# A change to a kernel

A Trainium2 kernel in Tile. Each change is traced through the code before it is run; then its result is given, and at the end why.

## The inputs

From the reference program:

~~~python
D_MODEL = 1024
BATCH = 1
SEQ = 256
DEPTH = 2
GRID_W = 64
CTX_LEN = 256
MIX_WIDTH = 2 * D_MODEL
SSD_WIDTH = D_MODEL
SSD_HEAD_DIM = 64
SSD_HEADS = SSD_WIDTH // SSD_HEAD_DIM
SSD_GROUPS = 2
SSD_HPG = SSD_HEADS // SSD_GROUPS
SSD_STATE = 128
SSD_CHUNK = 128
CONV_K = 3
CONV_CH = SSD_WIDTH + 2 * SSD_GROUPS * SSD_STATE
GLA_HEADS = 4
GLA_V_WIDTH = MIX_WIDTH - SSD_WIDTH
GLA_K_WIDTH = GLA_V_WIDTH // 2
GLA_DK = GLA_K_WIDTH // GLA_HEADS
GLA_DV = GLA_V_WIDTH // GLA_HEADS
GLA_GATE_RANK = 16
GLA_GATE_NORM = 16.0
GLA_CHUNK = 64
D_FF = 4 * D_MODEL
EPS = 1e-6
IN_COLS = (2 * SSD_WIDTH + 2 * SSD_GROUPS * SSD_STATE + 2 * SSD_HEADS
           + 2 * GLA_K_WIDTH + 2 * GLA_V_WIDTH + 2 * GLA_GATE_RANK)
kernel_name = 'hybrid_ssd_gla_prefix_dit_block'
_drawn_inputs = setup_inputs
def setup_inputs(seed: int = 0) -> dict:
    key = jax.random.key(seed)
    ks = jax.random.split(key, 24)
    D = D_MODEL
    f32 = jnp.float32
    def nrm(k, shape, scale):
        return jax.random.normal(k, shape, f32) * scale
    dt0 = jnp.exp(jax.random.uniform(ks[10], (DEPTH, 2, SSD_HEADS), f32)
                  * (math.log(0.1) - math.log(0.001)) + math.log(0.001))
    return {
        'x': nrm(ks[0], (BATCH, SEQ, D), 1.0),
        'c': nrm(ks[1], (BATCH, D), 1.0),
        'ctx': nrm(ks[2], (BATCH, CTX_LEN, D), 1.0),
        'c_ctx': nrm(ks[3], (D,), 1.0),
        'w_ada': nrm(ks[4], (DEPTH, D, 6 * D), 0.5 * D ** -0.5),
        'b_ada': nrm(ks[5], (DEPTH, 6 * D), 0.02),
        'norm1_g': 1.0 + nrm(ks[6], (DEPTH, D), 0.02),
        'w_in': nrm(ks[7], (DEPTH, D, IN_COLS), D ** -0.5),
        'conv_w': nrm(ks[8], (DEPTH, CONV_K, CONV_K, CONV_CH), 1.0 / CONV_K),
        'conv_b': nrm(ks[9], (DEPTH, CONV_CH), 0.02),
        'dt_bias': dt0 + jnp.log(-jnp.expm1(-dt0)),
        'a_log': jnp.log(jax.random.uniform(ks[11], (DEPTH, 2, SSD_HEADS), f32, minval=1.0, maxval=16.0)),
        'd_skip': 1.0 + nrm(ks[12], (DEPTH, 2, SSD_HEADS), 0.02),
        'ssd_norm_g': 1.0 + nrm(ks[13], (DEPTH, SSD_WIDTH), 0.02),
        'gla_w2': nrm(ks[14], (DEPTH, 2, GLA_GATE_RANK, GLA_K_WIDTH), GLA_GATE_RANK ** -0.5),
        'gla_b2': nrm(ks[15], (DEPTH, 2, GLA_K_WIDTH), 0.02),
        'gla_norm_g': 1.0 + nrm(ks[16], (DEPTH, GLA_DV), 0.02),
        'w_out': nrm(ks[17], (DEPTH, MIX_WIDTH, D), MIX_WIDTH ** -0.5),
        'norm2_g': 1.0 + nrm(ks[18], (DEPTH, D), 0.02),
        'w_ff1': nrm(ks[19], (DEPTH, D, D_FF), D ** -0.5),
        'w_ff2': nrm(ks[20], (DEPTH, D_FF, D), D_FF ** -0.5),
        'final_norm_g': 1.0 + nrm(ks[21], (D,), 0.02),
    }
def setup_inputs(seed=0):
    import zlib
    import numpy as np
    out = dict(_drawn_inputs(seed))
    spreads = {}
    factors = {'norm1_g': 4.978,
     'conv_b': 26.261,
     'd_skip': 200.0,
     'ssd_norm_g': 52.018,
     'gla_b2': 8.0,
     'gla_norm_g': 26.95,
     'norm2_g': 12.348,
     'final_norm_g': 20.732}
    for name, (base, spread) in spreads.items():
        noise = np.random.default_rng([zlib.crc32(name.encode()), seed]).standard_normal(out[name].shape)
        drawn = base * np.exp(spread * noise) if base else spread * noise
        out[name] = __import__('jax').numpy.asarray(drawn.astype(out[name].dtype))
    for name, factor in factors.items():
        out[name] = (out[name] * factor).astype(out[name].dtype)
    return out
~~~

## The kernel

This version passes the check below. Parts that the changes do not touch are left out, as marked.

~~~python
from contextlib import ExitStack
import concourse.bass as bass
import concourse.tile as tile
from concourse import mybir
from concourse.masks import make_identity
from concourse._compat import with_exitstack
F32 = mybir.dt.float32
BF16 = mybir.dt.bfloat16
F32R = mybir.dt.float32r
I32 = mybir.dt.int32
AF = mybir.ActivationFunctionType
ALU = mybir.AluOpType
PSUM = bass.MemoryType.PSUM
P = 128
D = 1024
KD = D // P
T = 512
EPS = 1e-6
C_Z, C_X, C_B, C_C, C_DT, C_Q, C_K, C_V, C_R, C_GA = (
    0, 1024, 2048, 2304, 2560, 2592, 3104, 3616, 4640, 5664)
@with_exitstack
def hybrid_kernel(ctx, tc, x, c, ctx_in, c_ctx, w_ada, b_ada, norm1_g, w_in, conv_w, conv_b,
# ... lines 23 to 25 left out
    V, S, G, PE = nc.vector, nc.scalar, nc.gpsimd, nc.tensor
    cp = ctx.enter_context(tc.tile_pool(name="cp", bufs=1))
    wp = ctx.enter_context(tc.tile_pool(name="wp", bufs=3))
    acc = ctx.enter_context(tc.tile_pool(name="acc", bufs=4, space=PSUM))
    spp = ctx.enter_context(tc.tile_pool(name="spp", bufs=4, space=PSUM))
    AHEAD = 700
    uid = [0]
    pool = [None]
    def nm(s):
        uid[0] += 1
        return f"{s}{uid[0]}"
    def spt():
        return spp.tile([P, 512], F32, tag="sp", name=nm("sp"))
    def act_(o, i, f, **kw):
        return S.activation(o, i, f, **kw)
    ident = cp.tile([P, P], F32, name="ident")
    make_identity(nc, ident)
    ones = cp.tile([P, 1], F32, name="ones")
    V.memset(ones, 1.0)
    mle_i = cp.tile([P, P], I32, name="mle_i")
    mge_i = cp.tile([P, P], I32, name="mge_i")
    mle = cp.tile([P, P], F32, name="mle")
    mge = cp.tile([P, P], F32, name="mge")
    for t_, sgn in ((mle_i, 1), (mle, 1), (mge_i, -1), (mge, -1)):
        G.memset(t_, 1)
        G.affine_select(t_, t_, pattern=[[sgn, P]], compare_op=ALU.is_ge, fill=0.0, base=0,
                        channel_multiplier=-sgn)
    m128 = cp.tile([P, 513], BF16, name="m128")
    m64 = cp.tile([P, 513], BF16, name="m64")
    for t_, s_ in ((m128, 128), (m64, 64)):
        V.memset(t_, 1.0)
        V.memset(t_[:, 0:513:s_], 0.0)
    sel = cp.tile([P, 48], F32R, name="sel")
    V.tensor_tensor(sel, ident[:, 0:48], ident[:, 64:112], op=ALU.add)
    comb = cp.tile([P, 2], F32, name="comb")
# ... lines 61 to 63 left out
    hT = cp.tile([P, KD, T], F32, name="hT")
    mods = [cp.tile([P, 48, 2], F32, name=f"mod{l}") for l in range(2)]
    gc1 = [cp.tile([P, KD, 2], F32, name=f"gc1_{l}") for l in range(2)]
    gc2 = [cp.tile([P, KD, 2], F32, name=f"gc2_{l}") for l in range(2)]
    cs = cp.tile([P, KD, 32], F32, name="cs")
    dtb = [cp.tile([48, 1], F32, name=f"dtb{l}") for l in range(2)]
    acol = [cp.tile([48, 1], F32, name=f"acol{l}") for l in range(2)]
    dsk = [cp.tile([P, 16], F32, name=f"dsk{l}") for l in range(2)]
    pA = cp.tile([P, P], F32, name="pA")
    pB = [cp.tile([P, 108], F32, name=f"pB{l}") for l in range(2)]
    pD = cp.tile([P, 84], F32, name="pD")
    with tc.tile_pool(name="st", bufs=1) as st:
        rD = st.tile([84, P], F32, name="rD")
# ... lines 77 to 85 left out
        for i in range(4):
            xt = st.tile([P, D], F32, name=f"xr{i}")
# ... lines 88 to 90 left out
        rA = st.tile([P, P], F32, name="rA")
# ... lines 92 to 94 left out
        rB = [st.tile([108, P], F32, name=f"rB{l}") for l in range(2)]
        for l in range(2):
            ld(rB[l], conv_w[l].rearrange("a b (f p) -> (a b f) p", p=P))
        dr = st.tile([P, 2, 2, 16], F32, name="dr")
        ld(dr, d_skip.unsqueeze(0).to_broadcast([P, 2, 2, 16]))
        for l in range(2):
# ... lines 101 to 107 left out
            V.tensor_scalar_mul(acol[l], acol[l], -1.0)
        def cols(dst, rows, n):
            ps = spt()
            PE.transpose(ps[:, 0:n], rows[0:n], ident[0:n, 0:n])
            V.tensor_copy(dst, ps[:, 0:n])
# ... lines 113 to 124 left out
    def bada(l, f):
        return pA[:, l * 48 + f:l * 48 + f + 1]
    cb_col = lambda l, f: pD[:, 16 + l * 12 + f:17 + l * 12 + f]
    sn_col = lambda l, f: pD[:, 40 + l * 8 + f:41 + l * 8 + f]
    b2_col = lambda l, d, h: pD[:, 56 + (l * 2 + d) * 4 + h:57 + (l * 2 + d) * 4 + h]
    fin_col = lambda f: pD[:, 72 + f:73 + f]
    gn_col = lambda l, f: pD[:, 80 + l * 2 + f:81 + l * 2 + f]
    cw_col = lambda l, ky, kx, f: pB[l][:, (ky * 3 + kx) * 12 + f:(ky * 3 + kx) * 12 + f + 1]
    def wraw(src, nk, ncol):
        raw = wp.tile([P, nk, ncol], F32, tag="wraw", name=nm("wr"))
        nc.sync.dma_start(raw, src.rearrange("(k p) c -> p k c", p=P))
        return raw
    def wsplit(raw, nk, ncol):
        hi = wp.tile([P, nk, ncol], F32R, tag="whi", name=nm("wh"))
        lo = wp.tile([P, nk, ncol], F32R, tag="wlo", name=nm("wl"))
        act_(hi, raw, AF.Copy)
        V.tensor_tensor(lo, raw, hi.bitcast(F32), op=ALU.subtract)
        return hi, lo
    def wblock(src, nk, ncol):
        with tc.high_priority(offset=AHEAD):
            return wsplit(wraw(src, nk, ncol), nk, ncol)
    def mm3(ps, a, b, start, stop):
        PE.matmul(ps, lhsT=a[0], rhs=b[0], start=start, stop=False)
        PE.matmul(ps, lhsT=a[0], rhs=b[1], start=False, stop=False)
        PE.matmul(ps, lhsT=a[1], rhs=b[0], start=False, stop=stop)
    def ada(l, blocks, rb=1):
        for b in blocks:
            ps = spt()
            for half in range(8 // rb):
                raw = pool[0].tile([P, rb, 512], F32, tag="t" if rb == 1 else "wada", name=nm("wa"))
                nc.sync.dma_start(raw, w_ada[l, half * rb * P:(half + 1) * rb * P, b * 512:b * 512 + 512]
                                  .rearrange("(k p) c -> p k c", p=P))
                for kk in range(rb):
                    k = half * rb + kk
                    j = k % 4
                    PE.matmul(ps[32 * j:32 * j + 32, :], lhsT=cs[:, k, :], rhs=raw[:, kk, :],
                              start=k < 4, stop=k >= 4, tile_position=(0, 32 * j))
            part = pool[0].tile([P, 512], F32, tag="t", name=nm("ada"))
            act_(part, ps, AF.Copy)
            p2 = spt()
            for i in range(4):
                PE.matmul(p2[:, 2 * i:2 * i + 2], lhsT=part[:, i * P:(i + 1) * P], rhs=comb,
                          start=True, stop=True)
            V.tensor_tensor(mods[l][:, b * 4:b * 4 + 4, :],
                            p2[:, 0:8].rearrange("p (a b) -> p a b", b=2),
                            pA[:, l * 48 + b * 4:l * 48 + b * 4 + 4].unsqueeze(2).to_broadcast([P, 4, 2]),
                            op=ALU.add)
    def gains(l, which):
        gc = (gc1, gc2)[which][l]
        s0 = 8 + 24 * which
        g0 = 96 + 16 * which + 8 * l
        V.scalar_tensor_tensor(gc, mods[l][:, s0:s0 + 8, :], 1.0,
                               pA[:, g0:g0 + 8].unsqueeze(2).to_broadcast([P, KD, 2]),
                               op0=ALU.add, op1=ALU.mult)
        return gc
    def rsqrt(src, n, mean, eps=EPS):
        v = cp.tile([P, n], F32, tag=f"rsv{n}", name=nm("rsv"), bufs=3)
        y = cp.tile([P, n], F32, tag=f"rsy{n}", name=nm("rsy"), bufs=3)
        t_ = cp.tile([P, n], F32, tag=f"rst{n}", name=nm("rst"), bufs=3)
        V.tensor_scalar(v, src, mean, eps, op0=ALU.mult, op1=ALU.add)
        act_(t_, v, AF.Ln)
        act_(y, t_, AF.Exp, scale=-0.5)
        V.tensor_tensor(t_, y, y, op=ALU.mult)
        V.tensor_tensor(t_, t_, v, op=ALU.mult)
        V.tensor_scalar(t_, t_, -0.5, 1.5, op0=ALU.mult, op1=ALU.add)
        V.tensor_tensor(y, y, t_, op=ALU.mult)
        return y
    def rms_stats(t0):
        n = (T - t0) // P
        ss = spt()
        for f in range(KD):
            sq = pool[0].tile([P, T], F32, tag="t", name=nm("sq"))
            act_(sq[:, t0:T], hT[:, f, t0:T], AF.Square)
            for i in range(n):
                PE.matmul(ss[:, i:i + 1], lhsT=sq[:, t0 + i * P:t0 + (i + 1) * P], rhs=ones,
                          start=f == 0 and i == 0, stop=f == KD - 1 and i == n - 1)
        return rsqrt(ss[:, 0:n], n, 1.0 / D)
    def segs(t0):
        return [(0, 256, 1), (256, 512, 0)] if t0 == 0 else [(256, 512, 0)]
    def norm_u(l, which, t0):
        y = rms_stats(t0)
        n = (T - t0) // P
        gc = gains(l, which)
        bc = spt()
        for i in range(n):
            PE.matmul(bc[:, t0 + i * P:t0 + (i + 1) * P], lhsT=y[:, i:i + 1].to_broadcast([P, P]),
                      rhs=ident, start=True, stop=True)
        u = []
        for f in range(KD):
            uh = pool[0].tile([P, T], F32R, tag="t", name=nm("uh"))
            ul = pool[0].tile([P, T], F32R, tag="t", name=nm("ul"))
            t_ = pool[0].tile([P, T], F32, tag="t", name=nm("nt"))
            V.tensor_tensor(t_[:, t0:T], hT[:, f, t0:T], bc[:, t0:T], op=ALU.mult)
            for a, b, v in segs(t0):
                V.tensor_scalar(t_[:, a:b], t_[:, a:b], gc[:, f, v:v + 1],
                                mods[l][:, 24 * which + f, v:v + 1], op0=ALU.mult, op1=ALU.add)
            act_(uh[:, t0:T], t_[:, t0:T], AF.Copy)
            V.tensor_tensor(ul[:, t0:T], t_[:, t0:T], uh[:, t0:T].bitcast(F32), op=ALU.subtract)
            u.append((uh, ul))
        return u
    def usl(u, k, a, b):
        return (u[k][0][:, a:b], u[k][1][:, a:b])
    def wsl(w, k, a, b):
        return (w[0][:, k, a:b], w[1][:, k, a:b])
    def proj_fm(w, u, c0, n, t0, evac, nk=KD):
        ncol = 256 if n % 256 == 0 else 128
        bk = 1024 // ncol
        for b in range(n // ncol):
            cc = c0 + b * ncol
            ws = [wblock(w[i * bk * P:(i + 1) * bk * P, cc:cc + ncol], bk, ncol) for i in range(nk // bk)]
            for f in range(ncol // P):
                ps = acc.tile([P, T], F32, tag="acc", name=nm("acc"))
                for k in range(nk):
                    mm3(ps[:, t0:T], wsl(ws[k // bk], k % bk, f * P, (f + 1) * P), usl(u, k, t0, T),
                        k == 0, k == nk - 1)
                with tc.high_priority(offset=AHEAD):
                    evac(b * (ncol // P) + f, ps)
    def proj_fk(w, u, c0, t0, evac, f0=0):
        pss = [acc.tile([P, T], F32, tag="acc", name=nm("acc")) for _ in range(4)]
        for b in range(4):
            wb = wblock(w[b * 2 * P:(b + 1) * 2 * P, c0:c0 + 512], 2, 512)
            for kk in range(2):
                k = b * 2 + kk
                for f in range(4):
                    mm3(pss[f][:, t0:T], wsl(wb, kk, f * P, (f + 1) * P), usl(u, k, t0, T), k == 0, k == KD - 1)
        for f in range(4):
            with tc.high_priority(offset=AHEAD):
                evac(f0 + f, pss[f])
    def proj_tm(w, u, c0, t0, evac):
        tl = list(range(t0 // P, 4))
        pss = {i: acc.tile([P, T], F32, tag="acc", name=nm("acc")) for i in tl}
        for b in range(4):
            wb = wblock(w[b * 2 * P:(b + 1) * 2 * P, c0:c0 + 512], 2, 512)
            for i in tl:
                for kk in range(2):
                    k = b * 2 + kk
                    mm3(pss[i], usl(u, k, i * P, (i + 1) * P), wsl(wb, kk, 0, 512), k == 0, k == KD - 1)
        for i in tl:
            with tc.high_priority(offset=AHEAD):
                evac(i, pss[i])
    def small(l, u):
        wv = w_in[l].rearrange("(k p) c -> p k c", p=P)
        w2 = mp.tile([112, 512], F32, tag="w2", name=nm("w2"), bufs=1)
        ps = acc.tile([P, T], F32, tag="acc", name=nm("acc"))
        for b in range(2):
            raw = wp.tile([P, 4, 112], F32, tag="wraw", name=nm("wr"))
# ... lines 271 to 281 left out
        ga = mp.tile([112, T], F32, tag="ga", name=nm("ga"), bufs=1)
        act_(ga[64:112], ps[64:112], AF.Copy)
        sA = mp.tile([112, T], F32, tag="t", name=nm("sA"))
        sB = mp.tile([112, T], F32, tag="t", name=nm("sB"))
        t1 = mp.tile([48, T], F32, tag="t", name=nm("t1"))
        t2 = mp.tile([48, T], F32, tag="t", name=nm("t2"))
        ahl = mp.tile([112, T], F32R, tag="ahl", name=nm("ahl"), bufs=1)
# ... lines 289 to 292 left out
        act_(t2, t2, AF.Exp, scale=-1.0)
        act_(t2, t2, AF.Ln, bias=1.0)
        V.scalar_tensor_tensor(t1, t1, 0.0, t2, op0=ALU.max, op1=ALU.add)
# ... lines 296 to 311 left out
        for s_ in (sA, sB):
# ... lines 313 to 315 left out
            tm = mp.tile([P, 4, 112], F32, tag=f"tm{len(tms)}", name=nm("tm"), bufs=1)
            act_(tm, pt[:, 0:448].rearrange("p (i r) -> p i r", r=112), AF.Copy)
            tms.append(tm)
        naf = mp.tile([P, 4, 16], F32, tag="naf", name=nm("naf"), bufs=1)
        V.tensor_scalar_mul(naf, tms[0][:, :, 0:16], -1.0)
        decs = []
        for d in range(2):
            pd = spt()
            row = P - 1 if d == 0 else 0
            for i in range(4):
                PE.matmul(pd[:, i * 16:i * 16 + 16], lhsT=ident[:, row:row + 1].to_broadcast([P, P]),
                          rhs=tms[1][:, i, 32 * d:32 * d + 16], start=True, stop=True)
            dec = mp.tile([P, 4, 16], F32, tag=f"dec{d}", name=nm("dec"), bufs=1)
            V.tensor_copy(dec, pd[:, 0:64].rearrange("p (i r) -> p i r", r=16))
            decs.append(dec)
        return dict(ga=ga, w2=w2, ahl=ahl, tm1=tms[0], naf=naf, tm2=tms[1], dec=decs)
    def mt(n="t"):
        return mp.tile([P, T], F32, tag="t", name=nm(n))
    def conv(l, f, ps, t0, dst):
        a = mt("cv")
        act_(a[:, t0:T], ps[:, t0:T], AF.Identity, bias=cb_col(l, f), scale=cw_col(l, 1, 1, f))
        if t0 == 0:
            for kx, o0, i0 in ((0, 1, 0), (2, 0, 1)):
                V.scalar_tensor_tensor(a[:, o0:o0 + 255], ps[:, i0:i0 + 255], cw_col(l, 1, kx, f),
                                       a[:, o0:o0 + 255], op0=ALU.mult, op1=ALU.add)
        a3 = a[:, 256:512].rearrange("p (y x) -> p y x", x=64)
        p3 = ps[:, 256:512].rearrange("p (y x) -> p y x", x=64)
        for ky in range(3):
            for kx in range(3):
                if ky == 1 and kx == 1:
                    continue
                y0, y1 = max(0, 1 - ky), min(4, 5 - ky)
                x0, x1 = max(0, 1 - kx), min(64, 65 - kx)
                V.scalar_tensor_tensor(a3[:, y0:y1, x0:x1],
                                       p3[:, y0 + ky - 1:y1 + ky - 1, x0 + kx - 1:x1 + kx - 1],
                                       cw_col(l, ky, kx, f), a3[:, y0:y1, x0:x1],
                                       op0=ALU.mult, op1=ALU.add)
        act_(dst[:, t0:T], a[:, t0:T], AF.Silu)
    def bcast(ap, n):
        return ap.unsqueeze(2).to_broadcast([ap.shape[0], ap.shape[1], n])
    def to_tok(src, dst):
        ps = spt()
        for i in range(4):
            PE.transpose(ps[:, i * P:(i + 1) * P], src[:, i * P:(i + 1) * P], ident)
        act_(dst, ps.rearrange("p (i c) -> p i c", c=P), AF.Copy)
    def to_heads(slabs, tl, gcol):
        t0 = tl[0] * P
        ps = spt()
        for i in tl:
            PE.transpose(ps[:, i * P:(i + 1) * P], slabs(i), ident)
        hh = mp.tile([P, T], F32R, tag="t", name=nm("hh"))
        hl = mp.tile([P, T], F32R, tag="t", name=nm("hl"))
        act_(hh[:, t0:T], ps[:, t0:T], AF.Copy, scale=gcol)
        V.scalar_tensor_tensor(hl[:, t0:T], ps[:, t0:T], gcol, hh[:, t0:T].bitcast(F32),
                               op0=ALU.mult, op1=ALU.subtract)
        return hh, hl
    def ssd_in(l, g, u, t0, after=None):
        r = {}
        xt = mp.tile([P, 4, 512], F32, tag="A", bufs=NA, name=nm("xt"))
        r["x"] = xt
        def evX(f, ps):
            sx = mt("sx")
            conv(l, g * 4 + f, ps, 0, sx)
            to_tok(sx, xt[:, :, f * P:(f + 1) * P])
        if after is not None:
            proj_fk(w_in[l], u, C_X + g * 512, 0, evX)
            r["sm"] = after()
        else:
            proj_fm(w_in[l], u, C_X + g * 512, 512, 0, evX)
        r["B"] = mt("BT")
        r["C"] = mt("CT")
        bt = mt("Bt").rearrange("p (i c) -> p i c", c=P)
        r["Bt"] = bt
        def evB(f, ps):
            conv(l, 8 + g, ps, 0, r["B"])
            to_tok(r["B"], bt)
        proj_fm(w_in[l], u, C_B + g * P, P, 0, evB)
        proj_fm(w_in[l], u, C_C + g * P, P, t0, lambda f, ps: conv(l, 10 + g, ps, t0, r["C"]))
        zt = mp.tile([P, 4, 512], F32, tag="A", bufs=NA, name=nm("zt"))
        r["z"] = zt
        proj_tm(w_in[l], u, C_Z + g * 512, t0, lambda i, ps: act_(zt[:, i, :], ps, AF.Silu))
        return r
    def ssd_scan(l, g, r, sm, t0):
        tl = list(range(t0 // P, 4))
        n = len(tl)
        BT, CT, Bt, xt, zt = r["B"], r["C"], r["Bt"], r["x"], r["z"]
        tm1, tm2, dec, ahl, naf = sm["tm1"], sm["tm2"], sm["dec"], sm["ahl"], sm["naf"]
        x4 = xt.rearrange("p i (h q) -> p i h q", q=64)
        y = mp.tile([P, 4, 512], F32, tag="A", bufs=NA, name=nm("y"))
        H = {}
        for d, order in ((0, (0, 1, 2, 3)), (1, (1, 0, 3, 2))):
            prev = None
            hst = mp.tile([P, 3, 512], F32, tag="A", bufs=NA, name=nm("H"))
            for idx, i in enumerate(order):
                H[d, i] = prev
                if idx == 3:
                    break
                xw = mt("xw")
                V.tensor_tensor(xw.rearrange("p (h q) -> p h q", q=64), x4[:, i],
                                bcast(tm2[:, i, 64 + 32 * d + 8 * g:72 + 32 * d + 8 * g], 64), op=ALU.mult)
                ps = spt()
                PE.matmul(ps, lhsT=Bt[:, i, :], rhs=xw, start=True, stop=True)
                nh = hst[:, idx]
                if prev is None:
                    act_(nh, ps, AF.Copy)
                else:
                    V.tensor_tensor(nh.rearrange("p (h q) -> p h q", q=64),
                                    prev.rearrange("p (h q) -> p h q", q=64),
# ... lines 424 to 429 left out
        for i in tl:
            for d in range(2):
                if H[d, i] is None:
                    continue
                ps = spt()
                PE.matmul(ps, lhsT=CT[:, i * P:(i + 1) * P], rhs=H[d, i], start=True, stop=True)
                e = bcast(tm2[:, i, 32 * d + 8 * g:32 * d + 8 * g + 8], 64)
                t_ = mt("yo")
                V.tensor_tensor(t_.rearrange("p (h q) -> p h q", q=64),
                                ps.rearrange("p (h q) -> p h q", q=64), e, op=ALU.mult)
                V.tensor_tensor(y[:, i], y[:, i], t_, op=ALU.add)
        pc = spt()
        for i in tl:
            PE.matmul(pc[:, i * P:(i + 1) * P], lhsT=BT[:, i * P:(i + 1) * P], rhs=CT[:, i * P:(i + 1) * P],
                      start=True, stop=True)
        cbf, cbb = mt("cbf"), mt("cbb")
        def v3(t_):
            return t_[:, t0:T].rearrange("p (i t) -> p i t", t=P)
        for dst, m in ((cbf, mle), (cbb, mge)):
            V.tensor_tensor(v3(dst), v3(pc), m.unsqueeze(1).to_broadcast([P, n, P]), op=ALU.mult)
        for hp in range(4):
            py = spt()
            for hh in range(2):
                hg = g * 8 + hp * 2 + hh
                gm = mt("gm")
                w = mt("w")
                for d in range(2):
                    pa = spt()
                    rr = 32 * d + hg
                    PE.matmul(pa[:, t0:T], lhsT=sel[0:112, rr:rr + 1].to_broadcast([112, P]),
                              rhs=ahl[:, t0:T], start=True, stop=True)
                    if d == 0:
                        for i in tl:
                            sl = slice(i * P, (i + 1) * P)
                            act_(gm[:, sl], pa[:, sl], AF.Identity, bias=naf[:, i, hg:hg + 1])
                    else:
                        for i in tl:
                            sl = slice(i * P, (i + 1) * P)
                            V.scalar_tensor_tensor(gm[:, sl], pa[:, sl], tm1[:, i, rr:rr + 1], gm[:, sl],
                                                   op0=ALU.subtract, op1=ALU.min)
                act_(gm[:, t0:T], gm[:, t0:T], AF.Exp)
                for i in tl:
                    sl = slice(i * P, (i + 1) * P)
                    act_(w[:, sl], cbf[:, sl], AF.Copy, scale=tm1[:, i, 64 + hg:65 + hg])
                    V.scalar_tensor_tensor(w[:, sl], cbb[:, sl], tm1[:, i, 96 + hg:97 + hg], w[:, sl],
                                           op0=ALU.mult, op1=ALU.add)
                V.tensor_tensor(w[:, t0:T], w[:, t0:T], gm[:, t0:T], op=ALU.mult)
                for i in tl:
                    PE.matmul(py[:, i * P + hh * 64:i * P + hh * 64 + 64], lhsT=w[:, i * P:(i + 1) * P],
# ... lines 479 to 481 left out
        ss = cp.tile([P, 4], F32, tag="ss", name=nm("ss"), bufs=2)
        for i in tl:
            V.tensor_tensor(y[:, i], y[:, i], zt[:, i], op=ALU.mult)
            act_(mt("sq"), y[:, i], AF.Square, accum_out=ss[:, i:i + 1])
        rs = rsqrt(ss[:, tl[0]:4], n, 1.0 / 512)
        for i in tl:
            V.tensor_scalar(y[:, i], y[:, i], rs[:, i - tl[0]:i - tl[0] + 1], None, op0=ALU.mult)
        return [to_heads(lambda i: y[:, i, f * P:(f + 1) * P], tl, sn_col(l, g * 4 + f)) for f in range(4)]
    def gla_in(l, p, u, t0):
        r = {"q": [], "k": []}
        def ev(key, t0_):
            def f_(f, ps):
                t_ = mt(key)
                act_(t_[:, t0_:T], ps[:, t0_:T], AF.Copy)
                r[key].append(t_)
            return f_
        proj_fm(w_in[l], u, C_K + p * 256, 256, 0, ev("k", 0))
        proj_fm(w_in[l], u, C_Q + p * 256, 256, t0, ev("q", t0))
        vt = mp.tile([P, 4, 512], F32, tag="A", bufs=NA, name=nm("vt"))
        rt = mp.tile([P, 4, 512], F32, tag="A", bufs=NA, name=nm("rt"))
        proj_tm(w_in[l], u, C_V + p * 512, 0, lambda i, ps: act_(vt[:, i, :], ps, AF.Copy))
        proj_tm(w_in[l], u, C_R + p * 512, t0, lambda i, ps: act_(rt[:, i, :], ps, AF.Silu))
        r["v"], r["r"] = vt, rt
        return r
    def gla_head(l, h, r, sm, t0):
        hh = h % 2
# ... lines 508 to 510 left out
        q, k, vt, rt = r["q"][hh], r["k"][hh], r["v"], r["r"]
        vsl = lambda i: vt[:, i, hh * 256:hh * 256 + 256]
        ql, kl, dc = [], [], []
        def v4(t_):
            return t_.rearrange("p (i s t) -> p i s t", s=2, t=64)
        for d in range(2):
            pg = spt()
            PE.matmul(pg, lhsT=sm["w2"][64 + 32 * d:80 + 32 * d, h * P:(h + 1) * P],
                      rhs=sm["ga"][64 + 32 * d:80 + 32 * d, :], start=True, stop=True)
            t1, t2 = mt("g1"), mt("g2")
            b2 = b2_col(l, d, h)
            V.tensor_scalar(t1, pg, b2, 0.0, op0=ALU.add, op1=ALU.min)
            act_(t2, pg, AF.Abs, bias=b2)
            act_(t2, t2, AF.Exp, scale=-1.0)
            act_(t2, t2, AF.Ln, bias=1.0)
            V.tensor_tensor(t1, t1, t2, op=ALU.subtract)
            if d == 0:
                V.tensor_tensor_scan(t2, m64[:, 0:T], t1, 0.0, op0=ALU.mult, op1=ALU.add)
            else:
                V.tensor_tensor_scan(t2[:, ::-1], m64[:, 1:T + 1][:, ::-1], t1[:, ::-1], 0.0,
                                     op0=ALU.mult, op1=ALU.add)
            act_(t1, t2, AF.Exp, scale=1.0 / 16)
            act_(t2, t2, AF.Exp, scale=-1.0 / 16)
            dd = mp.tile([P, 4, 2], F32, tag="dd", name=nm("dd"), bufs=4)
            e4 = v4(t1)
            V.tensor_copy(dd, e4[:, :, :, 63 if d == 0 else 0])
            qk = mp.tile([P, 2, 4, 3, 64], F32, tag="A", bufs=NA, name=nm("qk"))
            qq, kk = qk[:, 0], qk[:, 1]
            for s in range(2):
                V.scalar_tensor_tensor(qq[:, i0:4, 2 * s, :], v4(q)[:, i0:4, s], float(P) ** -0.5,
                                       e4[:, i0:4, s], op0=ALU.mult, op1=ALU.mult)
            V.tensor_tensor(kk[:, :, 0:3:2, :], v4(k), v4(t2), op=ALU.mult)
            first, second = (0, 1) if d == 0 else (1, 0)
            V.tensor_tensor(qq[:, i0:4, 1, :], qq[:, i0:4, 2 * second, :],
                            bcast(dd[:, i0:4, first], 64), op=ALU.mult)
# ... lines 546 to 550 left out
        sst = mp.tile([P, 2, 3, 256], F32, tag="A", bufs=NA, name=nm("St"))
        for d, order in ((0, (0, 1, 2, 3)), (1, (1, 0, 3, 2))):
            ko = 64 if d == 0 else 0
            pk = spt()
            km = mt("km")
            o3 = order[:3]
            for i in o3:
                PE.transpose(pk[:, i * P:(i + 1) * P], kl[d][:, i, ko:ko + P], ident)
            lo_, hi_ = min(o3) * P, (max(o3) + 1) * P
            if d == 0:
                act_(km[:, lo_:hi_], pk[:, lo_:hi_], AF.Copy)
            else:
                act_(km[:, 0:256], pk[:, 0:256], AF.Copy)
                act_(km[:, 384:512], pk[:, 384:512], AF.Copy)
            prev = None
            first, second = (0, 1) if d == 0 else (1, 0)
            for idx, i in enumerate(order):
                St[d, i] = prev
                if idx == 3:
                    break
                ps = spt()
                PE.matmul(ps[:, 0:256], lhsT=km[:, i * P:(i + 1) * P], rhs=vsl(i), start=True, stop=True)
                ns = sst[:, d, idx]
                d1 = dc[d][:, i, first:first + 1]
                d2 = dc[d][:, i, second:second + 1]
                if prev is None:
                    act_(ns, ps[:, 0:256], AF.Copy, scale=d2)
                else:
                    V.scalar_tensor_tensor(ns, prev, d1, ps[:, 0:256], op0=ALU.mult, op1=ALU.add)
                    V.tensor_scalar(ns, ns, d2, None, op0=ALU.mult)
                prev = ns
        att = []
        for d in range(2):
            pa = spt()
            for i in tl:
                for s in range(2):
                    PE.matmul(pa[64 * s:64 * s + 64, i * P:(i + 1) * P], lhsT=kl[d][:, i, 128 * s:128 * s + 64],
                              rhs=ql[d][:, i, 64 * s:64 * s + P], start=True, stop=True,
                              tile_position=(0, 64 * s))
            at = mt("at")
            G.memset(at, 0.0)
            m = mle_i if d == 0 else mge_i
            V.copy_predicated(at[:, t0:T].rearrange("p (i t) -> p i t", t=P),
                              m.unsqueeze(1).to_broadcast([P, n, P]),
                              pa[:, t0:T].rearrange("p (i t) -> p i t", t=P))
            att.append(at)
        V.tensor_tensor(att[0][:, t0:T], att[0][:, t0:T], att[1][:, t0:T], op=ALU.add)
        ss = cp.tile([P, 4], F32, tag="ss", name=nm("ss"), bufs=2)
        pos = {}
        for i in tl:
            if i % 2 == 0:
                po = spt()
            p_ = po[:, (i % 2) * 256:(i % 2) * 256 + 256]
            pos[i] = p_
            ops = [(att[0][:, i * P:(i + 1) * P], vsl(i))]
            for d in range(2):
                if St[d, i] is not None:
                    ops.append((ql[d][:, i, 64 * d:64 * d + P], St[d, i]))
            for j, (a, b) in enumerate(ops):
                PE.matmul(p_, lhsT=a, rhs=b, start=j == 0, stop=j == len(ops) - 1)
            act_(mt("sq")[:, 0:256], p_, AF.Square, accum_out=ss[:, i:i + 1])
        rs = rsqrt(ss[:, i0:4], n, 1.0 / 256)
        ozs = {}
        for i in tl:
            if i % 2 == 0:
                ozs[i] = mp.tile([P, 2, 256], F32, tag="t", name=nm("oz"))
                ozs[i + 1] = ozs[i]
            V.scalar_tensor_tensor(ozs[i][:, i % 2], pos[i], rs[:, i - i0:i - i0 + 1], rt[:, i, hh * 256:hh * 256 + 256],
                                   op0=ALU.mult, op1=ALU.mult)
        return [to_heads(lambda i: ozs[i][:, i % 2, f * P:(f + 1) * P], tl, gn_col(l, f)) for f in range(2)]
    def add_res(l, which, t0):
        def ev(f, ps):
            for a, b, v in segs(t0):
                V.scalar_tensor_tensor(hT[:, f, a:b], ps[:, a:b], mods[l][:, 16 + 24 * which + f, v:v + 1],
                                       hT[:, f, a:b], op0=ALU.mult, op1=ALU.add)
        return ev
    def out_part(l, row0, hd, t0):
        proj_fm(w_out[l, row0:row0 + 512], hd, 0, D, t0, add_res(l, 0, t0), nk=4)
    def ff(l, u, t0, hook):
        for qt in range(4):
            hid = []
            def ev(f, ps):
                hh = fp.tile([P, T], F32R, tag="t", name=nm("fh"))
                hl = fp.tile([P, T], F32R, tag="t", name=nm("fl"))
                t_ = fp.tile([P, T], F32, tag="t", name=nm("ft"))
                act_(t_[:, t0:T], ps[:, t0:T], AF.Relu)
                act_(hh[:, t0:T], t_[:, t0:T], AF.Square)
                V.tensor_tensor(t_[:, t0:T], t_[:, t0:T], t_[:, t0:T], op=ALU.mult)
                V.tensor_tensor(hl[:, t0:T], t_[:, t0:T], hh[:, t0:T].bitcast(F32), op=ALU.subtract)
                hid.append((hh, hl))
            if qt == 0:
                proj_fk(w_ff1[l], u, 0, t0, ev)
                proj_fm(w_ff1[l], u, 512, 512, t0, ev)
            else:
                proj_fm(w_ff1[l], u, qt * 1024, 1024, t0, ev)
            hook(qt)
            proj_fm(w_ff2[l, qt * 1024:(qt + 1) * 1024], hid, 0, D, t0, add_res(l, 1, t0))
    NA, NT = 7, 39
    with tc.tile_pool(name="sa", bufs=6, reuse_waits="tile") as sa:
        pool[0] = sa
        ada(0, range(0, 4), 4)
    for l in range(2):
        t0 = 0 if l == 0 else 256
        with tc.tile_pool(name=f"mp{l}", bufs=NT, reuse_waits="tile") as mp:
            pool[0] = mp
            u = norm_u(l, 0, 0)
            s0 = ssd_in(l, 0, u, t0, lambda: small(l, u))
            sm = s0["sm"]
            if l == 0:
                ada(0, (4, 5))
            hs0 = ssd_scan(l, 0, s0, sm, t0)
            s1 = ssd_in(l, 1, u, t0)
            out_part(l, 0, hs0, t0)
            hs1 = ssd_scan(l, 1, s1, sm, t0)
            g0 = gla_in(l, 0, u, t0)
            if l == 0:
                ada(0, range(6, 9))
            hg0 = gla_head(l, 0, g0, sm, t0) + gla_head(l, 1, g0, sm, t0)
            g1 = gla_in(l, 1, u, t0)
            if l == 0:
                ada(0, range(9, 12))
            hg1 = gla_head(l, 2, g1, sm, t0) + gla_head(l, 3, g1, sm, t0)
            out_part(l, 512, hs1, t0)
            out_part(l, 1024, hg0, t0)
            out_part(l, 1536, hg1, t0)
        with tc.tile_pool(name=f"fp{l}", bufs=54, reuse_waits="tile") as fp:
            pool[0] = fp
            u = norm_u(l, 1, t0)
            ff(l, u, t0, (lambda qt: ada(1, range(qt * 3, qt * 3 + 3))) if l == 0 else (lambda qt: None))
    with tc.tile_pool(name="op", bufs=4, reuse_waits="tile") as op:
        pool[0] = op
        pts = []
        for i in range(2):
            for b in range(2):
                pts.append((i, b, acc.tile([P, T], F32, tag="acc", name=nm("acc"))))
        for f in range(KD):
            V.tensor_scalar(hT[:, f, 0:256], hT[:, f, 256:T], fin_col(f), None, op0=ALU.mult)
            for i, b, ps in pts:
                if f // 4 == b:
                    PE.transpose(ps[:, f % 4 * P:f % 4 * P + P], hT[:, f, i * P:(i + 1) * P], ident)
        y = rms_stats(256)
        for i, b, ps in pts:
            ot = op.tile([P, 512], F32, tag="ot", name=nm("ot"))
# ... lines 694 to 698 left out
_INS = ['x', 'c', 'ctx', 'c_ctx', 'w_ada', 'b_ada', 'norm1_g', 'w_in', 'conv_w', 'conv_b', 'dt_bias', 'a_log',
        'd_skip', 'ssd_norm_g', 'gla_w2', 'gla_b2', 'gla_norm_g', 'w_out', 'norm2_g', 'w_ff1', 'w_ff2',
        'final_norm_g']
_OUTS = [((1, 256, 1024), 'float32')]
def kernel(**inputs):
# ... lines 704 to 710 left out
    for name in _INS:
        a = _np.ascontiguousarray(inputs[name])
        arrays[f"in_{name}_dram"] = a
        args.append(nc.dram_tensor(f"in_{name}_dram", a.shape, _mybir.dt.from_np(a.dtype), kind="ExternalInput").ap())
    for i, (shape, dtype) in enumerate(_OUTS):
        dt = _mybir.dt.from_np(_np.dtype(dtype))
        args.append(nc.dram_tensor(f"out_{i}_dram", shape, dt, kind="ExternalOutput").ap())
# ... lines 718 to 723 left out
~~~

## The check

Each version is built for the chip and then run in the instruction-level simulator with its race detector on. The run must end, and the outputs must be finite and agree with the reference within bounds. A version can fail by a data race, a semaphore race, a deadlock, NaN or inf, wrong values, a read of memory that it has not written, or a refusal by the build. The simulator fills memory that was never written with NaN and refuses most reads of bytes that still belong to an earlier tile. Tile gives a tile its slot at its first write; tiles of one tag take their slots in the order in which the code first writes them, while other ready work may be reordered; a deadlock over slots is found when the kernel is built. The race detector takes semaphore waits and drains, with what follows from them, as order. Queue order serves between TensorE's matmuls and transposes, except in the row-tile case below; on another engine it does not order a compute instruction's write after an earlier compute instruction's read, whatever the distance. It also counts as data races, when nothing orders them, two engines on one PSUM bank and 32-partition quadrant, reads included; two matmuls from different row tiles of one tiling mode into one bank and quadrant; and two Pool instructions in which different Q7 cores both read or both write the same 16 partitions, the cores being counted from each operand's start partition. A wait on an engine's compute instruction covers its earlier compute instructions. Most reads of SBUF or PSUM bytes last written under another tensor's name are refused, padding included.

## Change 1, to the kernel above

~~~diff
--- before.py
+++ after.py
@@ -140,26 +140,34 @@
         act_(hi, raw, AF.Copy)
         V.tensor_tensor(lo, raw, hi.bitcast(F32), op=ALU.subtract)
         return hi, lo
+    fill = []
+    nblk = [0]
     def wblock(src, nk, ncol):
+        nblk[0] += 1
+        if fill and nblk[0] % 4 == 0:
+            ada(*fill.pop(0))
         with tc.high_priority(offset=AHEAD):
             return wsplit(wraw(src, nk, ncol), nk, ncol)
     def mm3(ps, a, b, start, stop):
         PE.matmul(ps, lhsT=a[0], rhs=b[0], start=start, stop=False)
         PE.matmul(ps, lhsT=a[0], rhs=b[1], start=False, stop=False)
         PE.matmul(ps, lhsT=a[1], rhs=b[0], start=False, stop=stop)
-    def ada(l, blocks, rb=1):
+    def ada(l, blocks, rb=2):
         for b in blocks:
             ps = spt()
             for half in range(8 // rb):
-                raw = pool[0].tile([P, rb, 512], F32, tag="t" if rb == 1 else "wada", name=nm("wa"))
-                nc.sync.dma_start(raw, w_ada[l, half * rb * P:(half + 1) * rb * P, b * 512:b * 512 + 512]
-                                  .rearrange("(k p) c -> p k c", p=P))
+                src = w_ada[l, half * rb * P:(half + 1) * rb * P, b * 512:b * 512 + 512]
+                if rb == 2:
+                    raw = wraw(src, rb, 512)
+                else:
+                    raw = pool[0].tile([P, rb, 512], F32, tag="wada", name=nm("wa"))
+                    nc.sync.dma_start(raw, src.rearrange("(k p) c -> p k c", p=P))
                 for kk in range(rb):
                     k = half * rb + kk
                     j = k % 4
                     PE.matmul(ps[32 * j:32 * j + 32, :], lhsT=cs[:, k, :], rhs=raw[:, kk, :],
                               start=k < 4, stop=k >= 4, tile_position=(0, 32 * j))
-            part = pool[0].tile([P, 512], F32, tag="t", name=nm("ada"))
+            part = cp.tile([P, 512], F32, tag="part", name=nm("ada"))
             act_(part, ps, AF.Copy)
             p2 = spt()
             for i in range(4):
@@ -331,8 +339,10 @@
         return dict(ga=ga, w2=w2, ahl=ahl, tm1=tms[0], naf=naf, tm2=tms[1], dec=decs)
     def mt(n="t"):
         return mp.tile([P, T], F32, tag="t", name=nm(n))
+    def sc(n="s"):
+        return mp.tile([P, T], F32, tag="s", bufs=NS, name=nm(n))
     def conv(l, f, ps, t0, dst):
-        a = mt("cv")
+        a = mp.tile([P, T], F32, tag="cv", bufs=NC, name=nm("cv"))
         act_(a[:, t0:T], ps[:, t0:T], AF.Identity, bias=cb_col(l, f), scale=cw_col(l, 1, 1, f))
         if t0 == 0:
             for kx, o0, i0 in ((0, 1, 0), (2, 0, 1)):
@@ -350,7 +360,9 @@
                                        p3[:, y0 + ky - 1:y1 + ky - 1, x0 + kx - 1:x1 + kx - 1],
                                        cw_col(l, ky, kx, f), a3[:, y0:y1, x0:x1],
                                        op0=ALU.mult, op1=ALU.add)
+        dst = a if dst is None else dst
         act_(dst[:, t0:T], a[:, t0:T], AF.Silu)
+        return dst
     def bcast(ap, n):
         return ap.unsqueeze(2).to_broadcast([ap.shape[0], ap.shape[1], n])
     def to_tok(src, dst):
@@ -374,8 +386,7 @@
         xt = mp.tile([P, 4, 512], F32, tag="A", bufs=NA, name=nm("xt"))
         r["x"] = xt
         def evX(f, ps):
-            sx = mt("sx")
-            conv(l, g * 4 + f, ps, 0, sx)
+            sx = conv(l, g * 4 + f, ps, 0, None)
             to_tok(sx, xt[:, :, f * P:(f + 1) * P])
         if after is not None:
             proj_fk(w_in[l], u, C_X + g * 512, 0, evX)
@@ -410,7 +421,7 @@
                 H[d, i] = prev
                 if idx == 3:
                     break
-                xw = mt("xw")
+                xw = sc("xw")
                 V.tensor_tensor(xw.rearrange("p (h q) -> p h q", q=64), x4[:, i],
                                 bcast(tm2[:, i, 64 + 32 * d + 8 * g:72 + 32 * d + 8 * g], 64), op=ALU.mult)
                 ps = spt()
@@ -434,7 +445,7 @@
                 ps = spt()
                 PE.matmul(ps, lhsT=CT[:, i * P:(i + 1) * P], rhs=H[d, i], start=True, stop=True)
                 e = bcast(tm2[:, i, 32 * d + 8 * g:32 * d + 8 * g + 8], 64)
-                t_ = mt("yo")
+                t_ = sc("yo")
                 V.tensor_tensor(t_.rearrange("p (h q) -> p h q", q=64),
                                 ps.rearrange("p (h q) -> p h q", q=64), e, op=ALU.mult)
                 V.tensor_tensor(y[:, i], y[:, i], t_, op=ALU.add)
@@ -442,7 +453,7 @@
         for i in tl:
             PE.matmul(pc[:, i * P:(i + 1) * P], lhsT=BT[:, i * P:(i + 1) * P], rhs=CT[:, i * P:(i + 1) * P],
                       start=True, stop=True)
-        cbf, cbb = mt("cbf"), mt("cbb")
+        cbf, cbb = sc("cbf"), sc("cbb")
         def v3(t_):
             return t_[:, t0:T].rearrange("p (i t) -> p i t", t=P)
         for dst, m in ((cbf, mle), (cbb, mge)):
@@ -451,8 +462,8 @@
             py = spt()
             for hh in range(2):
                 hg = g * 8 + hp * 2 + hh
-                gm = mt("gm")
-                w = mt("w")
+                gm = sc("gm")
+                w = sc("w")
                 for d in range(2):
                     pa = spt()
                     rr = 32 * d + hg
@@ -482,7 +493,7 @@
         ss = cp.tile([P, 4], F32, tag="ss", name=nm("ss"), bufs=2)
         for i in tl:
             V.tensor_tensor(y[:, i], y[:, i], zt[:, i], op=ALU.mult)
-            act_(mt("sq"), y[:, i], AF.Square, accum_out=ss[:, i:i + 1])
+            act_(sc("sq"), y[:, i], AF.Square, accum_out=ss[:, i:i + 1])
         rs = rsqrt(ss[:, tl[0]:4], n, 1.0 / 512)
         for i in tl:
             V.tensor_scalar(y[:, i], y[:, i], rs[:, i - tl[0]:i - tl[0] + 1], None, op0=ALU.mult)
@@ -517,7 +528,7 @@
             pg = spt()
             PE.matmul(pg, lhsT=sm["w2"][64 + 32 * d:80 + 32 * d, h * P:(h + 1) * P],
                       rhs=sm["ga"][64 + 32 * d:80 + 32 * d, :], start=True, stop=True)
-            t1, t2 = mt("g1"), mt("g2")
+            t1, t2 = sc("g1"), sc("g2")
             b2 = b2_col(l, d, h)
             V.tensor_scalar(t1, pg, b2, 0.0, op0=ALU.add, op1=ALU.min)
             act_(t2, pg, AF.Abs, bias=b2)
@@ -552,7 +563,7 @@
         for d, order in ((0, (0, 1, 2, 3)), (1, (1, 0, 3, 2))):
             ko = 64 if d == 0 else 0
             pk = spt()
-            km = mt("km")
+            km = sc("km")
             o3 = order[:3]
             for i in o3:
                 PE.transpose(pk[:, i * P:(i + 1) * P], kl[d][:, i, ko:ko + P], ident)
@@ -587,7 +598,7 @@
                     PE.matmul(pa[64 * s:64 * s + 64, i * P:(i + 1) * P], lhsT=kl[d][:, i, 128 * s:128 * s + 64],
                               rhs=ql[d][:, i, 64 * s:64 * s + P], start=True, stop=True,
                               tile_position=(0, 64 * s))
-            at = mt("at")
+            at = sc("at")
             G.memset(at, 0.0)
             m = mle_i if d == 0 else mge_i
             V.copy_predicated(at[:, t0:T].rearrange("p (i t) -> p i t", t=P),
@@ -596,7 +607,7 @@
             att.append(at)
         V.tensor_tensor(att[0][:, t0:T], att[0][:, t0:T], att[1][:, t0:T], op=ALU.add)
         ss = cp.tile([P, 4], F32, tag="ss", name=nm("ss"), bufs=2)
-        pos = {}
+        pos, ozs = {}, {}
         for i in tl:
             if i % 2 == 0:
                 po = spt()
@@ -608,13 +619,12 @@
                     ops.append((ql[d][:, i, 64 * d:64 * d + P], St[d, i]))
             for j, (a, b) in enumerate(ops):
                 PE.matmul(p_, lhsT=a, rhs=b, start=j == 0, stop=j == len(ops) - 1)
-            act_(mt("sq")[:, 0:256], p_, AF.Square, accum_out=ss[:, i:i + 1])
+            if i % 2 == 0:
+                oz = sc("oz").rearrange("p (i c) -> p i c", c=256)
+            ozs[i] = oz
+            act_(oz[:, i % 2], p_, AF.Square, accum_out=ss[:, i:i + 1])
         rs = rsqrt(ss[:, i0:4], n, 1.0 / 256)
-        ozs = {}
         for i in tl:
-            if i % 2 == 0:
-                ozs[i] = mp.tile([P, 2, 256], F32, tag="t", name=nm("oz"))
-                ozs[i + 1] = ozs[i]
             V.scalar_tensor_tensor(ozs[i][:, i % 2], pos[i], rs[:, i - i0:i - i0 + 1], rt[:, i, hh * 256:hh * 256 + 256],
                                    op0=ALU.mult, op1=ALU.mult)
         return [to_heads(lambda i: ozs[i][:, i % 2, f * P:(f + 1) * P], tl, gn_col(l, f)) for f in range(2)]
@@ -626,7 +636,7 @@
         return ev
     def out_part(l, row0, hd, t0):
         proj_fm(w_out[l, row0:row0 + 512], hd, 0, D, t0, add_res(l, 0, t0), nk=4)
-    def ff(l, u, t0, hook):
+    def ff(l, u, t0):
         for qt in range(4):
             hid = []
             def ev(f, ps):
@@ -643,9 +653,8 @@
                 proj_fm(w_ff1[l], u, 512, 512, t0, ev)
             else:
                 proj_fm(w_ff1[l], u, qt * 1024, 1024, t0, ev)
-            hook(qt)
             proj_fm(w_ff2[l, qt * 1024:(qt + 1) * 1024], hid, 0, D, t0, add_res(l, 1, t0))
-    NA, NT = 7, 39
+    NA, NT, NS, NC = 6, 32, 8, 3
     with tc.tile_pool(name="sa", bufs=6, reuse_waits="tile") as sa:
         pool[0] = sa
         ada(0, range(0, 4), 4)
@@ -653,30 +662,32 @@
         t0 = 0 if l == 0 else 256
         with tc.tile_pool(name=f"mp{l}", bufs=NT, reuse_waits="tile") as mp:
             pool[0] = mp
+            if l == 0:
+                fill += [(0, (b,)) for b in range(4, 12)]
             u = norm_u(l, 0, 0)
             s0 = ssd_in(l, 0, u, t0, lambda: small(l, u))
             sm = s0["sm"]
-            if l == 0:
-                ada(0, (4, 5))
             hs0 = ssd_scan(l, 0, s0, sm, t0)
             s1 = ssd_in(l, 1, u, t0)
+            hs1 = ssd_scan(l, 1, s1, sm, t0)
             out_part(l, 0, hs0, t0)
-            hs1 = ssd_scan(l, 1, s1, sm, t0)
             g0 = gla_in(l, 0, u, t0)
-            if l == 0:
-                ada(0, range(6, 9))
             hg0 = gla_head(l, 0, g0, sm, t0) + gla_head(l, 1, g0, sm, t0)
             g1 = gla_in(l, 1, u, t0)
-            if l == 0:
-                ada(0, range(9, 12))
             hg1 = gla_head(l, 2, g1, sm, t0) + gla_head(l, 3, g1, sm, t0)
             out_part(l, 512, hs1, t0)
             out_part(l, 1024, hg0, t0)
             out_part(l, 1536, hg1, t0)
-        with tc.tile_pool(name=f"fp{l}", bufs=54, reuse_waits="tile") as fp:
+            while fill:
+                ada(*fill.pop(0))
+        with tc.tile_pool(name=f"fp{l}", bufs=56, reuse_waits="tile") as fp:
             pool[0] = fp
+            if l == 0:
+                fill += [(1, (b,)) for b in range(12)]
             u = norm_u(l, 1, t0)
-            ff(l, u, t0, (lambda qt: ada(1, range(qt * 3, qt * 3 + 3))) if l == 0 else (lambda qt: None))
+            ff(l, u, t0)
+            while fill:
+                ada(*fill.pop(0))
     with tc.tile_pool(name="op", bufs=4, reuse_waits="tile") as op:
         pool[0] = op
         pts = []
~~~

### Trace

1. The diff, hunk by hunk.
- `wblock`: every fourth call traces one queued `ada` block first. `ada` default `rb=2`, its loads go to tag `wraw` of `wp` (3 slots); `part` moves to `cp`, tag `part`, 1 slot.
- `sc`: new tag `s` in `mp`, 8 slots. `conv`: `a` moves to tag `cv`, 3 slots; Silu in place when `dst` is None.
- `evX` uses the in-place result.
- `ssd_scan`: `xw`, `yo`, `cbf`, `cbb`, `gm`, `w`, `sq` move from `t` to `s`.
- `gla_head`: `g1`, `g2`, `km`, `at`, `oz` move to `s`; the Square output lands in `oz`.
- `ff` loses `hook`. `NA` 7 to 6, `NT` 39 to 32, `fp` 54 to 56. `out_part(l, 0, ...)` moves after the second `ssd_scan`; `ada` calls go to `fill`.

2. SBUF, per partition, against the passing version. `mp` before: 7×8 + 39×2 = 134 KiB. After: 6×8 + 32×2 + 8×2 + 3×2 = 48+64+16+6 = 134 KiB. `cp` grows by 2 KiB (`part`, 512×4 B), so the `mp` phase grows by 2 KiB. The `fp` phase goes from 108 to 112+2 = 114 KiB, well under the `mp` phase. The `ada` tile [P,2,512] fp32 is 4096 B, equal to [P,4,256] and [P,8,128], so `wraw` keeps its size. The total cannot be formed with lines left out; a refusal for 2 KiB remains possible.

3. When is `mods[0]` written? `wblock` calls in layer 0, counted by `nblk`: `proj_fk` X 1-4, B 5, C 6, z 7-10; group 1: X 11-14, B 15, C 16, z 17-20. Blocks 4..8 are traced at calls 4, 8, 12, 16, 20. `out_part(0,0)` has `ncol=256`, `bk=4`, `nk=4`: calls 21-24, block 9 at 24. `add_res(l, 0)` reads columns 16..23, that is blocks 4 and 5, traced at calls 4 and 8. `gla_in` p=0: k 25-26, q 27-28, v 29-32: blocks 10 and 11 at 28 and 32. `norm_u(0,1)` and the ff gate need columns 24..47, blocks 6..11, all traced before. `mods[1]`: 64 ff calls give 16 chances for 12 blocks, and the first read is in layer 1. Every read has its writer earlier in the trace.

4. Does `ada` inside `wblock` block on `wraw`? Each weight `raw` is released after `wsplit`. At call 28, `ws` holds one `whi`/`wlo` pair from call 27, which can take the third slot beside the two of k, and `ada` needs only `wraw`, `sp` and `part`. Its `ps` and `p2` take two of four `sp` slots and depend on no projection output. `acc` tiles open in `proj_fk` are a different pool. `part` is freed by the four `p2` matmuls before the next block. No cycle here.

5. Tag `s`, 8 slots. In `ssd_scan`, `cbf` and `cbb` live through the `hp` loop, plus `gm`, `w`: 4 needed. In `gla_head`, `t1`/`t2` of one direction: 2; later `att[0]`, `att[1]` and two `oz`: 4. For `oz`, `tl` starts at 0 or 2, both even, so `oz` is defined; `act_(oz[:, i % 2], p_, AF.Square, ...)` writes first, then the `scalar_tensor_tensor` overwrites the same bytes, a write-after-write within one tile, and it also reads `rs`, which descends from the `accum_out` of those Squares. The tag suffices.

6. Tag `cv`. `a[:, t0:T]` is written by the Identity activation before any read; for X, `t0` is 0, so `to_tok` reads 512 written columns. One live tile per evacuation against 3 slots closes it.

7. Tag `A`, 6 slots. `ssd_scan`: `xt`, `zt`, `y`, two `hst`: 5. `gla_head`: `vt`, `rt`, two `qk`, `sst`: 5; the second head waits for the first head's release, which needs nothing later. Lines 546-550 are left out. Five fit in six.

8. Tag `t`, now 32 slots. Which tiles are pinned by readers that come later in the trace? `norm_u` leaves 8×(`uh`,`ul`) = 16 tiles, read until `proj_tm(w_in[l], u, C_R + p * 512, ...)` of `gla_in(l, 1, ...)`. Each `ssd_scan` returns four `to_heads` pairs = 8 tiles; each `gla_head` two pairs = 4 tiles.
- During scan 1: `u` 16, `hs0` 8, BT/CT/Bt 3 = 27. At its end BT/CT/Bt are released, `hs1` adds 8: 16+8+8 = 32, exactly full.
- `out_part(l, 0, hs0)` allocates no `t` tile and frees 8: 24.
- `gla_in` p=0: two `k`, two `q`: 28. Head 0 frees `q[0]`, `k[0]`, adds 4: 30. Head 1 frees 2, adds 4: 32.
- Held now: `u` 16, `hs1` 8 (last reader `out_part(l, 512, hs1, t0)`), `hg0` 8 (last reader `out_part(l, 1024, hg0, t0)`).
- `gla_in(l, 1, u, t0)`: `ev` does `t_ = mt(key)` and writes it. That is a 33rd slot.

The passing code had the same 32 pinned with 39 slots, leaving 7 for the 4 `q`/`k` tiles and working tiles until `u` was released, which agrees with its constant.

9. Can reordering free a slot? `hs1` is released only when `out_part(l, 512, ...)` runs. That needs `wraw`, `whi`, `wlo` and `acc` tiles, and tiles of one tag are first written in code order, so its tiles come after all of `gla_in` p=1. In `gla_in` p=1, `acc` has 4 slots: the k projection takes two, the q projection two. Their readers are the `act_(t_[:, t0_:T], ps[:, t0_:T], AF.Copy)` evacuations, each needing a `t` slot. The next `acc` tiles, `pss` of `proj_tm` for v, find no slot until one of those four is evacuated. `u` is released only after the r projection, which follows v on `acc`. The `hg0` tiles precede the new `k` tile in tag order, so all 8 have slots by then, and `hs1` likewise.
The chain: `k` tile waits for a `t` slot; a `t` slot waits for the release of `u`, `hs1` or `hg0`; each needs `acc` tiles ordered behind the four unevacuated ones; those wait for the `k`/`q` tiles. Lines left out can only add `t` tiles, not release these. The cycle closes in layer 0 on every schedule.

10. Weighing. The slot cycle on tag `t` in step 9 follows from printed lines and holds on every schedule; the build should find it. The only rival met as early is the 2 KiB growth of step 2, which is possible but unshown. The `fill`, `s`, `cv` and `A` changes closed. The forecast is a deadlock over slots at the first `k` evacuation of `gla_in(0, 1, ...)`.

Verdict before the run: it deadlocks (chance of passing: 4 in 100).

### Result

The version deadlocked.

~~~text
DeadlockException: Deadlock detected!
Tile wh621_3431 (needed by I-3433, InstActivation from kernel.py::40) is waiting for a slot of tag 'whi' of pool 'wp' (bufs=3); all of that tag's slots are held by wh612_3341, wh615_3371, wh618_3401.
Tile acc607_3335 (needed by I-3345, InstMatmult from kernel.py::152) is waiting for a slot of tag 'acc' of pool 'acc' (bufs=4); all of that tag's slots are held by acc591_3213, acc593_3240, acc601_3279, acc603_3306.
Tile wr633_3527 (needed by I-3528, InstDMACopy from kernel.py::135) is waiting for a slot of tag 'wraw' of pool 'wp' (bufs=3); all of that tag's slots are held by wr620_3429, wr627_3467, wr630_3497.
Tile k592_3238 (needed by I-3239, InstActivation from kernel.py::40) is waiting for a slot of tag 't' of pool 'mp0' (bufs=32); all of that tag's slots are held by hh401_2257, hh404_2266, hh407_2275, hh410_2284, hh541_3036, hh544_3045, hh580_3188, hh583_3197, hl402_2258, hl405_2267, hl408_2276, hl411_2285, hl542_3037, hl545_3046, hl581_3189, hl584_3198, uh46_383, uh49_391, uh52_399, uh55_407, uh58_415, uh61_423, uh64_431, uh67_439, ul47_384, ul50_392, ul53_400, ul56_408, ul59_416, ul62_424, ul65_432, ul68_440.
If the tiles on a line above must be live at the same time, raise bufs= for their tag or give some of them another tag.
  line 729, in kernel: with _tile.TileContext(nc) as tc:
~~~

## Trying a fix

Steps 8 and 9 found this: `k592_3238` is the 33rd tile of tag 't' (bufs=32), and four unevacuated `acc` tiles block `acc607_3335`. A repair must free slots before `gla_in(l, 1, ...)`; projecting `hs1` after `gla_in(l, 0, ...)` frees eight without more SBUF.

~~~diff
--- before.py
+++ after.py
@@ -673,8 +673,8 @@
             out_part(l, 0, hs0, t0)
             g0 = gla_in(l, 0, u, t0)
+            out_part(l, 512, hs1, t0)
             hg0 = gla_head(l, 0, g0, sm, t0) + gla_head(l, 1, g0, sm, t0)
             g1 = gla_in(l, 1, u, t0)
             hg1 = gla_head(l, 2, g1, sm, t0) + gla_head(l, 3, g1, sm, t0)
-            out_part(l, 512, hs1, t0)
             out_part(l, 1024, hg0, t0)
             out_part(l, 1536, hg1, t0)
~~~

`hs1` is released before the heads, so `gla_in(l, 1, ...)` peaks at `u` 16, `hg0` 8 and four `q`/`k` tiles: 28 of 32. The earlier peak of exactly 32 after scan 1 was passed in the failed build. The `ada` blocks of layer 0 still end at call 32, before the moved projection. Residual order changes only rounding. A hidden risk remains in the 2 KiB of `part` and in phases the build had not reached. Chance of passing: 86 in 100.

The patched version passed the check.

The run confirms that releasing `hs1` before the heads lets the build finish and the outputs agree; the patched version was not run on a chip. This cures the fault. It gives up the `hs1` projection as work available after the second `gla_in`. "Residual order changes only rounding" is false: the four `out_part` calls keep their order among themselves, so the additions to `hT` do too. "A repair must free slots before `gla_in(l, 1, ...)`" is too strict: the message also offers more `bufs` for the tag, or another tag for some of its tiles, where SBUF has room. The exact fit of 32 after the second scan stays, with no spare slot.

## Why change 1 failed

The rule is Tile's, as the check states it: a tile gets its slot at its first write, and tiles of one tag are first written in code order. A write that must happen before the holders' last readers therefore needs a slot that none of those readers has to free.

Before the change, `NT` was 39: with 32 tiles pinned, the seven spare slots took the four `q` and `k` tiles, so the evacuations could run.

On a chip. The build stops while the instructions are being ordered, so no program exists and nothing reaches a chip.

The trace in hindsight. Steps 8 and 9 decided it, and the message's holders match their count.

The patched version settles two doubts. It leaves every pool size of the change alone, so the 2 KiB of `part` in step 2 fits. The `s`, `cv` and `A` slots of steps 5 to 7 suffice in the patched order, and no cycle runs through `ada` there, as step 4 found, although steps 5 and 7 counted with lines of `ssd_scan` and `gla_head` left out.

Step 3 assumed that `small`, whose lines are partly left out, makes no `wblock` call. The passing run does not show at which calls the blocks were traced, only that the outputs agree.

To carry over. When a change lowers a tag's `bufs` or moves the last readers of its tiles later, count the tiles whose last reader comes later in the code, then check whether a write ahead of those readers needs one more slot of that tag while those readers wait for that write, through data or, as here, through a PSUM slot that the write must free.
